# A change to a kernel

A Trainium2 kernel in Tile. Each change is traced through the code before it is run; then its result is given, and at the end why.

## The inputs

From the reference program:

~~~python
D_MODEL = 1024
BATCH = 1
SEQ = 2048
DEPTH = 1
CHUNK = 64
POOL_WIDTH = D_MODEL // 2
POOL_GROUPS = 4
POOL_GROUP_DIM = POOL_WIDTH // POOL_GROUPS
POOL_WINDOWS = (2, 4, 8, 16)
CONV_WIDTH = D_MODEL // 2
CONV_K = 31
D_FF = 4 * D_MODEL
IN_COLS = POOL_WIDTH + 2 * CONV_WIDTH + 2 * D_MODEL
EPS = 1e-6
kernel_name = "hybrid_pool_conformer_conv_gated_block"
_drawn_inputs = setup_inputs
def setup_inputs(seed: int = 0) -> dict:
    key = jax.random.key(seed)
    ks = jax.random.split(key, 20)
    L, D = DEPTH, D_MODEL
    nrm = lambda k, shape, fan_in: jax.random.normal(k, shape, jnp.float32) * (fan_in ** -0.5)
    gain = lambda k, shape: 1.0 + 0.05 * jax.random.normal(k, shape, jnp.float32)
    return {
        "x": jax.random.normal(ks[0], (BATCH, SEQ, D), jnp.float32),
        "norm_mix_pre": gain(ks[1], (L, D)),
        "w_in": nrm(ks[2], (L, D, IN_COLS), D),
        "pool_w": nrm(ks[3], (L, POOL_GROUPS, POOL_GROUP_DIM, POOL_GROUP_DIM), POOL_GROUP_DIM),
        "pool_scale": gain(ks[4], (L, POOL_WIDTH)),
        "w_pool_out": nrm(ks[5], (L, POOL_WIDTH, D), POOL_WIDTH),
        "conv_w": nrm(ks[6], (L, CONV_K, CONV_WIDTH), CONV_K),
        "conv_b": 0.02 * jax.random.normal(ks[7], (L, CONV_WIDTH), jnp.float32),
        "conv_ln_g": gain(ks[8], (L, CONV_WIDTH)),
        "conv_ln_b": 0.02 * jax.random.normal(ks[9], (L, CONV_WIDTH), jnp.float32),
        "w_conv_out": nrm(ks[10], (L, CONV_WIDTH, D), CONV_WIDTH),
        "w_o": nrm(ks[11], (L, D, D), D),
        "norm_mix_post": gain(ks[12], (L, D)),
        "norm_mlp_pre": gain(ks[13], (L, D)),
        "w_up": nrm(ks[14], (L, D, D_FF), D),
        "w_down": nrm(ks[15], (L, D_FF, D), D_FF),
        "norm_mlp_post": gain(ks[16], (L, D)),
    }
def setup_inputs(seed=0):
    import zlib
    import numpy as np
    out = dict(_drawn_inputs(seed))
    spreads = {}
    factors = {'conv_b': 3.583, 'conv_ln_b': 6.818}
    for name, (base, spread) in spreads.items():
        noise = np.random.default_rng([zlib.crc32(name.encode()), seed]).standard_normal(out[name].shape)
        drawn = base * np.exp(spread * noise) if base else spread * noise
        out[name] = __import__('jax').numpy.asarray(drawn.astype(out[name].dtype))
    for name, factor in factors.items():
        out[name] = (out[name] * factor).astype(out[name].dtype)
    return out
~~~

## The kernel

This version passes the check below. Parts that the changes do not touch are left out, as marked.

~~~python
from contextlib import ExitStack, contextmanager
import concourse.bass as bass
import concourse.tile as tile
from concourse import mybir
from concourse._compat import with_exitstack
from concourse.masks import make_identity
F32 = mybir.dt.float32
F32R = mybir.dt.float32r
I32 = mybir.dt.int32
AF = mybir.ActivationFunctionType
ALU = mybir.AluOpType
NOSYNC = mybir.DependencyInfo(mybir.DependencyClass.NoSync, mybir.DependencyReason.SCHED_ONLY)
P = 128
D = 1024
SEQ = 2048
T = 512
TB = 1024
NB = SEQ // TB
DC = D // P
CPS = DC // 2
CW = 512
CC = CW // P
TAPS = 31
DFF = 4096
SLABS = DFF // D
WINDOWS = (2, 4, 8, 16)
HALO = 16
# ... lines 28 to 35 left out
C_LG = 16
C_LB = 20
C_POST = 24
C_MPRE = 32
# ... lines 40 to 48 left out
def f32(ap):
    return ap.bitcast(F32)
# ... lines 51 to 64 left out
):
    nc = tc.nc
    def pool(name, bufs, stack=ctx, **kw):
        return stack.enter_context(tc.tile_pool(name=name, bufs=bufs, **kw))
    PS = dict(space=bass.MemoryType.PSUM)
# ... lines 70 to 76 stand in the diff
    ps_mm = pool("psmm", 3, **PS)
    ps_rb = pool("psrb", 2, **PS)
    seq = [0]
    def nm(s):
        seq[0] += 1
        return f"{s}_{seq[0]}"
    def mk(pl, tag, dt=F32, shape=(P, TB)):
        return pl.tile(list(shape), dt, tag=tag, name=nm(tag))
    def dram(tag, shape=(P, TB), dt=F32):
        return p_dram.tile(list(shape), dt, tag=nm(tag), name=nm(tag))
    def two(ap):
        return ap.rearrange("p (c t) -> p c t", c=2)
    def per_token(ap):
        return ap.unsqueeze(1).to_broadcast([P, 2, T])
    def add(o, a, b):
        return nc.vector.tensor_tensor(o, a, b, op=ALU.add)
    def sub(o, a, b):
        return nc.vector.tensor_tensor(o, a, b, op=ALU.subtract)
    def mul(o, a, b):
        return nc.vector.tensor_tensor(o, a, b, op=ALU.mult)
    def load(o, src):
        return nc.sync.dma_start(o, src)
# ... lines 99 to 104 left out
    def ordered(i):
        to = marks.get(mybir.EngineType.PE)
        if to is not None:
            tc.add_manual_dep(i.ins, to.name, NOSYNC, reason="main line")
        return i
    @contextmanager
    def behind():
        traced = nc.cur_bb.bb.instructions
        last, at = traced[-1], dict(marks)
        yield
        start = next(k for k in reversed(range(len(traced))) if traced[k] is last) + 1
        for i in traced[start:]:
            to = at.get(i.engine, at.get(mybir.EngineType.PE))
            if to is not None:
                tc.add_manual_dep(i, to.name, NOSYNC, reason="background")
    cst = p_const.tile([P, NCONST], F32, tag="cst", name="cst")
    ident = p_const.tile([P, P], F32, tag="ident", name="ident")
    make_identity(nc, ident)
    ones = p_const.tile([P, P], F32R, tag="ones", name="ones")
    nc.gpsimd.memset(f32(ones), 1.0)
    inv_d = p_const.tile([P, 1], F32, tag="invd", name="inv_d")
# ... lines 126 to 133 stand in the diff
    ud = [dram("ud", (P, HALO + SEQ)) for _ in range(CC)]
    def clear_halos():
        for c in range(CC):
            load(vd[c][:, : TAPS - 1], zero)
            load(ud[c][:, :HALO], zero[:, :HALO])
    sad, sbd, mad, x1d = (
        {(b, c, t): dram(tag) for b in range(NB) for c in range(CPS) for t in (0, 1)}
        for tag in ("sad", "sbd", "mad", "x1d")
    )
    yd, zd, mxd = (
        {(b, c, p): dram(tag, dt=dt) for b in range(NB) for c in range(CC) for p in parts}
        for tag, dt, parts in (("yd", F32, (0,)), ("zd", F32, (0, 1)), ("mxd", F32, (0, 1)))
    )
    fd, lod = {}, {}
    def col(i):
        return cst[:, i : i + 1]
    def split(src, pl, tag):
        hi = mk(pl, tag, F32R)
        lo = mk(pl, tag, F32R)
        nc.scalar.copy(hi, src)
        sub(lo, src, f32(hi))
        return hi, lo
    def split_w(src, n=TB, low=None):
        hi = mk(p_wh, "wh", F32R)
        lo = mk(p_wl, "wl", F32R)
        nc.scalar.copy(hi[:, :n], src[:, :n])
        if low is None:
            sub(lo[:, :n], src[:, :n], f32(hi[:, :n]))
        else:
            load(f32(lo), low)
        return hi, lo
    ahead = [AHEAD]
    def load_w(src, n=TB):
        with tc.high_priority(offset=ahead[0]):
            raw = mk(p_wr, "wr")
            load(raw[:, :n], src)
            return split_w(raw, n)
    def passes(n):
        order = [(0, k, p) for k in range(n - 1) for p in (0, 1)]
        order += [(1, k, 0) for k in range(n - 1)]
        return order + [(0, n - 1, 0), (0, n - 1, 1), (1, n - 1, 0)]
    def matmuls(ps, w, at, rhs, start=True, stop=True, main=True):
        order = passes(len(rhs))
        for n, (wp, k, xp) in enumerate(order):
            i = nc.tensor.matmul(
                ps,
                w[wp][:, (at + k) * P : (at + k + 1) * P],
                rhs[k][xp],
                start=start and n == 0,
                stop=stop and n == len(order) - 1,
                skip_group_check=True,
            )
            if main and n == 0:
                ordered(i)
        return i
    def psum(lab):
        return ps_mm.tile([P, TB], F32, tag="mm", name=nm(lab))
    def cell_rhs(cells):
        return [
            tuple(part[:, c * T : (c + 1) * T] for part in cell) for cell in cells for c in (0, 1)
        ]
    def product(ps, w, cells, start=True, stop=True):
        rhs = cell_rhs(cells)
        i = [matmuls(ps[:, q * T : (q + 1) * T], w, 4 * q, rhs, start, stop) for q in (0, 1)]
        mark(i[1])
    kept = {}
    def weight_parts(src, key, b, keep, raw):
        s = {}
        def get(q):
            if q not in raw:
                raw[q] = mk(p_wr, "wr")
                load(raw[q], src[q])
            return raw[q]
        def minus(a, b, op=sub):
            o = mk(p_ws, "ws")
            op(o, a, b)
            return o
        def source(i):
# ... lines 212 to 220 stand in the diff
                s[1] = minus(get(2), get(3), add)
            if i == 6:
                s[2] = minus(s[1], get(0))
                return s[2]
            if i == 5:
                return s[1]
            return minus(get(1), s[2])
        def save(i, what, tile):
            kept[key, i, what] = dram("kept")
# ... lines 230 to 235 stand in the diff
                save(i, "low", w[1])
                if keep == "sums" and i not in (1, 2, 4):
                    save(i, "sum", t)
            return w
        return part
    later, due = [], []
    def flush():
        while due:
            load(*due.pop())
        due.extend(later)
        later.clear()
    def token_parts(ops, raw, pl, tag, tmp):
        def minus(a, b):
            o = mk(*tmp)
            sub(o, a, b)
            return o
        J = (0, 1)
        B = [(0, 0), (1, 0)], [(0, 1), (1, 1)], [(2, 0), (3, 0)], [(2, 1), (3, 1)]
        def both(i, cells):
            ops[i] = []
# ... lines 256 to 258 left out
        t1, t2 = {}, {}
# ... lines 260 to 269 left out
        yield from both(3, lambda j: raw(*B[3][j]))
        yield from both(7, lambda j: minus(raw(2 + j, 1), raw(j, 1)))
        yield from both(4, lambda j: minus(raw(2 + j, 0), t2[j]))
    class Parts:
        def __init__(self, gen):
            self.ops = {}
# ... lines 276 to 281 stand in the diff
            return self.ops[i]
    class Octet:
        def __init__(self, src, u, b, parts, sink, lab, keep=None, raw=None):
            self.parts, self.sink, self.lab = parts, sink, lab
            self.raw = raw or {}
            self.weight = weight_parts(src[u], (lab, u), b, keep, self.raw)
            self.ps = {}
        def held(self, ps):
# ... lines 290 to 296 stand in the diff
            acc = {1: "x", 2: "z", 6: "x", 5: "y", 7: "x", 3: "y", 4: "x"}[i]
            if i in (1, 2, 5):
                self.ps[acc] = psum(self.lab)
            ps = self.ps[acc]
            product(ps, w, cells, start=i in (1, 2, 5), stop=i in (2, 3, 4))
            flush()
# ... lines 303 to 309 stand in the diff
                self.s5 = self.held(ps)
            elif i == 7:
                self.sink(1, 1, ps, self.s5)
            elif i == 3:
                self.sink(0, 1, ps, self.s6)
            else:
                self.sink(1, 0, ps, None)
            bg()
    def run_octets(octets, bg):
# ... lines 319 to 325 stand in the diff
    def small(tag, n, dt=F32):
        return mk(p_sm, tag, dt, (P, 2 * G))[:, :n]
    def root_acc(st, ss, inv_n, at=0, start=None, stop=True):
        for g in range(G):
            nc.tensor.matmul(
                st[:, at + g : at + g + 1], ss[:, g * P : (g + 1) * P], inv_n,
# ... lines 332 to 340 left out
    def root_dve(st, q=None):
# ... lines 342 to 347 left out
        else:
            t = sm("s1")
            mul(t, st, q)
            t2 = sm("s2")
# ... lines 352 to 358 left out
        for _ in range(3):
# ... lines 360 to 376 left out
        for i, part in enumerate((yh, yl)):
# ... lines 378 to 385 left out
        rb = mk(ps_rb, "rb", F32, (P, T))
# ... lines 387 to 393 left out
        with tc.high_priority(offset=URGENT):
            return spread_pe(spread_dve(root_dve(st), tmp))
    def spread_steps(y, tmp, lag, got):
        halves = range(y.shape[1] // G)
# ... lines 398 to 401 left out
    def inv_rms_steps(ss, inv_n, tmp, lag, got):
        st = root_pe(*ss, inv_n=inv_n)
        yield lag
        yield from spread_steps(root_dve(st), tmp, lag, got)
    class Squares:
        def __init__(self, tmp):
            self.tmp, self.ss = tmp, None
        def add(self, src, scale=1.0):
            sq = mk(*self.tmp)
            nc.scalar.activation(sq, src, AF.Square, scale=scale)
            if self.ss is None:
                self.ss = sq
            else:
                add(self.ss, self.ss, sq)
        def total(self):
            o = self.ss[:, :T]
            add(o, o, self.ss[:, T:])
            return o
# ... lines 420 to 426 stand in the diff
    p_v = pool("pv", 2, early)
    BIG, TR = (p_big, "big"), (p_tr, "tr")
    W = HALO + TB
    def tr(dt=F32):
        return mk(*TR, dt)
    def window(n=TB):
        return mk(p_v, "v", F32, (P, n))
    ORDER_X = tuple((c, t) for t in (0, 1) for c in (0, 1, 2, 3))
    def gained(dst, src, gain, c):
        for i in (0, 1):
            s = slice(i * T, (i + 1) * T)
            nc.scalar.activation(dst[:, s], src[:, s], AF.Copy, scale=col(gain + 2 * c + i))
    def lazily(make):
        kept = {}
        def get(c, t):
            if (c, t) not in kept:
                kept[c, t] = make(c, t)
            return kept[c, t]
        return get
    def load_x(b, x, keys=ORDER_X):
# ... lines 447 to 450 left out
    def squares_of(x, t, st):
        for c in range(CPS):
            sq = tr()
# ... lines 454 to 462 left out
        with tc.high_priority(offset=URGENT):
# ... lines 464 to 476 left out
    def second_half():
        with tc.high_priority(offset=URGENT):
            sq = Squares(TR)
            for c in range(CPS):
                sq.add(x0[c, 1])
            ss = sq.total()
            for c in range(CPS):
                gained(x0[c, 1], x0[c, 1], C_PRE, c)
        def rest():
# ... lines 486 to 492 left out
        return rest()
    def first_parts(ops):
        def make(c, t):
            with tc.high_priority(offset=URGENT):
                mul(two(x0[c, t]), two(x0[c, t]), per_token(r0[t]))
            return x0[c, t]
# ... lines 499 to 505 stand in the diff
                x = tr()
                load(x, xt[b, c, t])
                yield 1
                sq.add(x)
            yield 1
            ss = sq.total()
# ... lines 512 to 518 stand in the diff
        r = r_in[b]
        def make(c, t):
            gained(x[c, t], x[c, t], C_PRE, c)
            mul(two(x[c, t]), two(x[c, t]), per_token(r[:, t * T : (t + 1) * T]))
            return x[c, t]
        yield from token_parts(ops, lazily(make), *BIG, TR)
# ... lines 525 to 530 left out
    def glu(b, parts, raw=(None, None)):
        def one(u):
            sg = {}
            def sink(m, t, ps, s):
                g = block_out(ps, s)
                if m == 0:
                    sg[t] = g if s is not None else tr()
                    mark(nc.scalar.activation(sg[t], g, AF.Sigmoid))
                else:
                    sg[t, 1] = g
                if t in sg and (t, 1) in sg:
                    o = sg[t]
                    mul(o, o, sg[t, 1])
                    for i in (0, 1):
                        at = TAPS - 1 + b * TB + t * T
                        load(vd[2 * u + i][:, at : at + T], o[:, i * T : (i + 1) * T])
            return Octet(w_in, u, b, parts, sink, "glu", "sums", raw[u])
        return [one(0), one(1)]
    def pool_in(b, parts):
        def sink(m, t, ps, s):
            o = block_out(ps, s)
            if o is ps:
                o = tr()
                mark(nc.scalar.copy(o, ps))
            for i in (0, 1):
                at = HALO + b * TB + t * T
                load(ud[2 * m + i][:, at : at + T], o[:, i * T : (i + 1) * T])
        return [Octet(w_in, 2, b, parts, sink, "pool", "sums")]
    def gate(b, parts, at, to, lab, keep):
        def one(u):
            def sink(m, t, ps, s):
                g = block_out(ps, s)
                o = tr() if g is ps else g
                mark(nc.scalar.activation(o, g, AF.Sigmoid))
                store(to[b, u + 2 * m, t], o)
# ... lines 566 to 572 stand in the diff
            return v
        v = None
        for c in groups:
            if v is None:
                v = get(c)
                yield 1
            nv = None
            acc = mk(p_y, "y")
            for k in range(TAPS):
                wk = col(C_CW + c * TAPS + k)
                if k == 0:
                    nc.vector.tensor_scalar(
                        acc, v[:, :TB], wk, col(C_CB + c), op0=ALU.mult, op1=ALU.add
                    )
                else:
# ... lines 588 to 594 stand in the diff
            if c == 0:
                sums[b] = mk(p_ss, "sm")
                nc.vector.tensor_copy(sums[b], acc)
            else:
                add(sums[b], sums[b], acc)
            load(yd[b, c, 0], acc)
            yield
# ... lines 602 to 661 stand in the diff
            load(u, ud[g][:, HALO + b * TB : HALO + b * TB + TB])
            return s, u
        s, u = get(0)
        yield 1
        for g in range(CC):
# ... lines 667 to 673 stand in the diff
            if b == 0:
                mul(
                    s[:, HALO : HALO + w],
                    s[:, HALO : HALO + w],
                    cst[:, C_CNT + g * HALO : C_CNT + g * HALO + w],
                )
            nc.vector.scalar_tensor_tensor(
# ... lines 681 to 695 stand in the diff
                lo, ps, col(C_PSC + g), f32(hi), op0=ALU.mult, op1=ALU.subtract
            )
            yield
            load(mxd[b, g, 0], f32(hi))
            load(mxd[b, g, 1], f32(lo))
            yield
    def fetch(d, b):
        cells = []
        for c in range(CC):
            hl = mk(*BIG, F32R), mk(*BIG, F32R)
# ... lines 706 to 709 left out
    def fetch_spread(d, b):
        homes = [BIG] * CC + [(p_ws, "ws")] * 2 + [TR] * 2
        cells = {}
        for n, (p, c) in enumerate((p, c) for p in (0, 1) for c in range(CC)):
            cells[c, p] = mk(*homes[n], F32R)
            load(f32(cells[c, p]), d[b, c, p])
        return [(cells[c, 0], cells[c, 1]) for c in range(CC)]
    def half(cells, t):
        return [tuple(p[:, t * T : (t + 1) * T] for p in hl) for hl in cells]
    def ahead_by_one(keys, fetch_one):
        nxt = fetch_one(keys[0])
        for i, k in enumerate(keys):
            cur = nxt
            if i + 1 < len(keys):
                nxt = fetch_one(keys[i + 1])
            yield k, cur
    def branch_a(b, mixed, bg):
        def gate_of(k):
            sg = tr()
            load(sg, sad[(b, *k)])
            return sg
        keys = [(c, t) for c in range(CPS) for t in (0, 1)]
        for (c, t), sg in ahead_by_one(keys, gate_of):
            if t == 0:
                w = load_w(w_po[c])
            ps = psum("A")
            for q in (0, 1):
                i = matmuls(ps[:, q * T : (q + 1) * T], w, CC * q, half(mixed, t))
            mark(i)
            with tc.high_priority(offset=URGENT):
                mark(mul(sg, ps, sg))
            load(mad[b, c, t], sg)
            bg()
    def merge(b, bg):
        z = fetch(zd, b)
        merged = {}
        def gate_of(k):
            sg, ma = tr(), tr()
# ... lines 748 to 756 stand in the diff
                i = matmuls(ps[:, q * T : (q + 1) * T], w, CC * q, half(z, t))
            mark(i)
            mark(mul(sg, ps, sg))
            add(sg, sg, ma)
            merged[c, t] = split(sg, *BIG)
# ... lines 762 to 770 stand in the diff
                ws = [load_w(w_o[2 * c + i]) for i in (0, 1)]
                for t in ts:
                    ps = psum("wo")
                    for i in (0, 1):
                        i_mm = matmuls(
                            ps[:, i * T : (i + 1) * T], ws[i], 0,
                            cell_rhs([merged[k, t] for k in range(CPS)]),
                        )
                    mark(i_mm)
                    o[c, t] = mk(*BIG)
# ... lines 781 to 791 stand in the diff
                    load(x[c, t], xt[b, c, t])
            def roots(ts=ts, sq=sq):
                def got(k, rb):
                    rbs[ts[k]] = rb
                with tc.high_priority(offset=URGENT):
                    ss = [sq[t].total() for t in ts]
                    st = root_pe(*ss, inv_n=inv_d)
                    y = root_dve(st)
                    g = spread_steps(y, TR, 1, got)
                    next(g)
# ... lines 802 to 814 stand in the diff
            sq = Squares(buf)
            for c in range(0, CPS, 2):
                x = [mk(*buf) for _ in (0, 1)]
                for i in (0, 1):
                    load(x[i], x1d[b, c + i, t])
# ... lines 820 to 823 left out
            ss = sq.total()
# ... lines 825 to 830 left out
        q = p_const.tile([P, 2 * G], F32, tag=f"q{b}", name=f"q{b}")
        mul(q, r, r)
        for t in (0, 1):
            q2[b, t] = q[:, t * G : (t + 1) * G]
        yield
# ... lines 836 to 841 stand in the diff
                    mark(add(o, ps, s))
                    ps = o
                mark(nc.scalar.activation(o, ps, AF.Relu))
                nc.scalar.activation(o, o, AF.Square)
                f[m, t] = o
# ... lines 847 to 866 stand in the diff
            return Octet(w_up, u, b, parts, sink, "up")
        return [one(u) for u in range(2 * SLABS)]
    def chain_of(*gens):
        for g in gens:
            yield from g
    class Lane:
        def __init__(self, rate, *gens):
            self.rate, self.gens, self.credit, self.wait = rate, list(gens), 0, 0
# ... lines 875 to 887 left out
        def empty(self):
            with behind():
                for g in self.gens:
                    drain(g)
            self.gens = []
    lanes = []
    def bg():
        with behind():
            for lane in lanes:
                lane()
    def drain(gen):
        for _ in gen:
            pass
    def empty():
        for lane in lanes:
            lane.empty()
        lanes.clear()
    def run(*octets):
        run_octets([o for group in octets for o in group], bg)
# ... lines 907 to 909 left out
    ahead[0] = 45
    parts = Parts(first_parts)
    lanes += [Lane(1, rest0)]
    o1, o2 = glu(0, parts, first_raw)
    tail = Lane(1.9, conv_steps(0, (0,)))
    stats = Lane(1, in_stats(1))
    def then(f, o, at=4):
        was = o.run
        def run(i, *a):
            was(i, *a)
            if i == at:
                f()
        o.run = run
        return o
    def after_glu():
# ... lines 925 to 931 stand in the diff
        [then(after_glu, o1), then(lambda: lanes.append(stats), o2)],
        [then(more, pi)],
        gate(0, parts, 3, sad, "ga", "lows"),
        gate(0, parts, 5, sbd, "gb", "sums"),
    )
    stats.empty()
    rest = tail.gens
    mixed = fetch(mxd, 0)
# ... lines 940 to 968 stand in the diff
        if n[0] <= 3:
            with behind():
# ... lines 971 to 982 stand in the diff
    empty()
    early.close()
    p_fo = pool("pfo", 5)
# ... lines 986 to 993 stand in the diff
    DOWN_LAST = (1, 6, 5, 3, 7, 4, 2)
    wsum, lows = {}, {}
    def last_weights():
        def fetch_one(k):
            o, i = k
            got = [fo()]
# ... lines 1000 to 1005 left out
        keys = [(o, i) for o in (0, 1) for i in DOWN]
        for (o, i), got in ahead_by_one(keys, fetch_one):
# ... lines 1008 to 1029 left out
    def weights_down(s):
        raw = lambda o, q: w_down[2 * s + o, q]
        held = {}
        def get(o, q):
            t = mk(p_wr, "wr")
            load(t, raw(o, q))
            return t
        def source(i, o):
            if i == 5:
                t = held[o] = mk(p_ws, "ws")
                add(t, get(o, 2), get(o, 3))
                return t
            if i == 6:
                t = held[o]
                sub(t, t, get(o, 0))
                return t
            if i == 3:
                t = held[o]
                sub(t, get(o, 1), t)
                return t
            if i == 7:
                t = mk(p_ws, "ws")
                sub(t, get(o, 0), get(o, 2))
                return t
            return get(o, {1: 0, 2: 1, 4: 3}[i])
        def part(i, o):
            with tc.high_priority(offset=AHEAD):
                if s < LAST:
                    return split_w(source(i, o))
                if (i, o) in wsum:
                    t = mk(p_wr, "wr")
                    load(t, wsum[i, o])
                else:
                    t = source(i, o)
                hi, lo = mk(p_wh, "wh", F32R), mk(p_wl, "wl", F32R)
                nc.scalar.copy(hi, t)
# ... lines 1066 to 1072 stand in the diff
            2: ((1, 0), None),
            6: ("t2", None),
            4: ((1, 0), "t2"),
# ... lines 1076 to 1082 stand in the diff
        with tc.high_priority(offset=AHEAD):
# ... lines 1084 to 1093 stand in the diff
                        fd[b, u, "t2"] = dram("fd")
                        load(fd[b, u, "t2"], t)
                    else:
                        sub(t, t, t2)
                hi, lo = fo(F32R), tr(F32R)
                nc.scalar.copy(hi, t)
# ... lines 1100 to 1102 left out
    def down_product(s, i, b, w, cells):
        for o in (0, 1):
            ps = psum("down")
            product(ps, w[o], cells)
            if s == 0:
                acc[i, o, b] = mk(*BIG)
                mark(nc.scalar.copy(acc[i, o, b], ps))
            elif s < LAST:
                a = acc[i, o, b]
# ... lines 1112 to 1123 stand in the diff
        c00, c01, c10, c11 = (acc[k, o, b] for k in (2, 3, 4, 5))
        def to(c, what):
            mark(add(c, c, what))
        if i == 1:
            u[o] = mk(*BIG)
            mark(nc.scalar.copy(u[o], ps))
# ... lines 1130 to 1150 left out
    class Finish:
# ... lines 1152 to 1195 left out
        def at_end(self):
            with tc.high_priority(offset=URGENT):
                st = root_psum()
                root_acc(st, self.ss, inv_d, start=True, stop=False)
                for c in self.order[2:]:
                    y = self.ready[c]
                    sq = tr()
# ... lines 1203 to 1211 left out
                self.rb = spread_pe(dg)
                for c in self.order:
                    self.finish(c)
    fin = {(b, t): Finish(b, t) for b in range(NB) for t in (0, 1)}
    jobs = [(s, i, b) for s in range(LAST) for i in DOWN for b in range(NB)]
    jobs += [(LAST, i, b) for b in range(NB) for i in DOWN_LAST]
# ... lines 1218 to 1224 stand in the diff
    nxt = got[0]
    for n, (s, i, b) in enumerate(jobs):
        if s < LAST and i == DOWN[0] and b == 0:
            part = weights_down(s)
# ... lines 1229 to 1245 stand in the diff
    import numpy as np
    import concourse.bacc as bacc
    from concourse.bass_utils import run_bass_kernel_spmd
# ... lines 1249 to 1252 left out
    def pairs(w):
# ... lines 1254 to 1282 left out
    arrays = {
        "xt": g["x"].reshape(NB, 2, T, CPS, 2, P).transpose(0, 3, 1, 5, 4, 2).reshape(NB, CPS, 2, P, TB),
        "w_in": octets(g["w_in"], IN_OCTS),
        "w_pool": g["pool_w"].transpose(1, 0, 2).reshape(P, CW),
        "w_po": pairs(g["w_pool_out"]).reshape(4, P, D),
        "w_co": pairs(g["w_conv_out"]).reshape(4, P, D),
        "w_o": tiles(g["w_o"]).reshape(8, P, D),
        "w_up": octets(g["w_up"], up_octs),
        "w_down": np.concatenate([octets(w, ((0, 2), (1, 3))) for w in g["w_down"].reshape(4, D, D)]),
# ... lines 1292 to 1298 stand in the diff
        block_kernel(tc, *args)
    r = run_bass_kernel_spmd(nc, [arrays], core_ids=[0])
    y = np.asarray(r.results[0]["out"]).reshape(NB, CPS, 2, P, 2, T)
    return y.transpose(0, 2, 5, 1, 4, 3).reshape(1, SEQ, D)
~~~

## The check

Each version is built for the chip and then run in the instruction-level simulator with its race detector on. The run must end, and the outputs must be finite and agree with the reference within bounds. A version can fail by a data race, a semaphore race, a deadlock, NaN or inf, wrong values, a read of memory that it has not written, or a refusal by the build. The simulator fills memory that was never written with NaN and refuses most reads of bytes that still belong to an earlier tile. Tile gives a tile its slot at its first write; tiles of one tag take their slots in the order in which the code first writes them, while other ready work may be reordered; a deadlock over slots is found when the kernel is built.

## Change 1, to the kernel above

~~~diff
--- before.py
+++ after.py
@@ -70,7 +70,7 @@
     p_const = pool("const", 1)
     p_dram = pool("dram", 1, space=bass.MemoryType.DRAM)
     p_sm = pool("psm", 4)
-    p_wr = pool("pwr", 5)
+    p_wr = pool("pwr", 4)
     p_ws = pool("pws", 2)
     p_wh = pool("pwh", 3)
     p_wl = pool("pwl", 3)
@@ -126,8 +126,6 @@
     nc.gpsimd.memset(inv_d, 1.0 / D)
     inv_c = p_const.tile([P, 1], F32, tag="invc", name="inv_c")
     nc.gpsimd.memset(inv_c, 1.0 / CW)
-    mean_c = p_const.tile([P, P], F32R, tag="meanc", name="mean_c")
-    nc.gpsimd.memset(f32(mean_c), 1.0 / CW)
     zero = p_const.tile([P, TAPS - 1], F32, tag="zero", name="zero")
     nc.gpsimd.memset(zero, 0.0)
     vd = [dram("vd", (P, TAPS - 1 + SEQ)) for _ in range(CC)]
@@ -212,9 +210,10 @@
             if i in (1, 2, 4):
                 return get({1: 0, 2: 1, 4: 3}[i])
             if (key, i, "sum") in kept and b:
-                t = mk(p_wr, "wr")
-                load(t, kept[key, i, "sum"])
-                return t
+                if ("s", i) not in raw:
+                    raw["s", i] = mk(p_wr, "wr")
+                    load(raw["s", i], kept[key, i, "sum"])
+                return raw["s", i]
             if i == 7:
                 return minus(get(0), get(2))
             if i in (5, 6) and 1 not in s:
@@ -230,6 +229,12 @@
             later.append((kept[key, i, what], f32(tile)))
         def part(i):
             with tc.high_priority(offset=ahead[0]):
+                for q in {1: (0,), 2: (1,), 4: (3,), 7: (0, 2), 5: (2, 3), 6: (2, 3, 0), 3: (1,)}[i]:
+                    if (key, i, "sum") not in kept or not b:
+                        get(q)
+                if (key, i, "sum") in kept and b:
+                    source(i)
+            with tc.high_priority(offset=40):
                 t = source(i)
                 w = split_w(t, low=kept[key, i, "low"] if keep and b else None)
             if keep and not b:
@@ -276,6 +281,10 @@
             self.gen = gen(self.ops)
         def step(self):
             next(self.gen, None)
+        def some(self, raw, n):
+            self.raw = raw
+            for _ in range(n):
+                self.step()
         def need(self, i):
             while len(self.ops.get(i, ())) < 2:
                 next(self.gen)
@@ -290,7 +299,7 @@
             s = tr()
             mark(nc.scalar.copy(s, ps))
             return s
-        def run(self, i, then, bg):
+        def run(self, i, then, bg, hold=False):
             w, cells = self.weight(i), self.parts.need(i)
             if then is not None:
                 self.parts.need(then)
@@ -303,7 +312,7 @@
             if i == 1:
                 self.s1 = self.held(ps)
             elif i == 2:
-                self.sink(0, 0, ps, self.s1)
+                self.sink(0, 0, self.held(ps) if hold else ps, self.s1)
             elif i == 6:
                 self.s6 = self.held(ps)
             elif i == 5:
@@ -319,7 +328,7 @@
         jobs = [(octets[k], i) for k, i in START]
         jobs += [(o, i) for o in octets[2:] for i in ORDER]
         for n, (o, i) in enumerate(jobs):
-            o.run(i, jobs[n + 1][1] if n + 1 < len(jobs) else None, bg)
+            o.run(i, jobs[n + 1][1] if n + 1 < len(jobs) else None, bg, n == 3)
             if n == 3:
                 o.raw.clear()
     G = T // P
@@ -420,7 +429,7 @@
     def none():
         pass
     p_big = pool("pbig", 28)
-    p_tr = pool("ptr", 8)
+    p_tr = pool("ptr", 9)
     early = ExitStack()
     p_y = pool("py", 1, early)
     p_ss = pool("pss", 1, early)
@@ -499,7 +508,7 @@
         return token_parts(ops, lazily(make), *BIG, TR)
     r_in = {}
     def in_stats(b):
-        r = mk(p_ss, "r")
+        r = mk(p_ss, "r", F32, (P, W))[:, :TB]
         for t in (0, 1):
             sq = Squares(TR)
             for c in range(CPS):
@@ -512,7 +521,7 @@
             yield 3
             def got(_, rb):
                 nc.scalar.copy(r[:, t * T : (t + 1) * T], rb)
-            yield from inv_rms_steps([ss], inv_d, TR, 3, got)
+            yield from inv_rms_steps([ss], inv_d, TR, 4, got)
         r_in[b] = r
     def input_parts(b, ops):
         x = load_x(b, {})
@@ -566,7 +575,7 @@
             return Octet(w_in, at + u, b, parts, sink, lab, keep)
         return [one(0), one(1)]
     sums = {}
-    def conv_steps(b, groups):
+    def conv_steps(b, groups, ahead=True):
         def get(c):
             v = window(TAPS - 1 + TB)
             load(v, vd[c][:, b * TB : b * TB + TAPS - 1 + TB])
@@ -588,7 +597,7 @@
                     nc.vector.scalar_tensor_tensor(
                         acc, v[:, k : k + TB], wk, acc, op0=ALU.mult, op1=ALU.add
                     )
-                if k == 15 and c != groups[-1]:
+                if ahead and k == 15 and c != groups[-1]:
                     nv = get(c + 1)
                 yield
             v = nv
@@ -602,60 +611,59 @@
     def norm_steps(b, lag):
         sh, sl = split(sums[b], *TR)
         yield 3
-        mu = mk(p_y, "y")
+        mu = mk(p_ss, "r", F32, (P, W))[:, :TB]
         y = {}
         def prefetch(c):
-            y[c] = window()
+            y[c] = tr()
             load(y[c], yd[b, c, 0])
+        prefetch(0)
         for t in (0, 1):
             s = slice(t * T, (t + 1) * T)
             rb = mk(ps_rb, "rb", F32, (P, T))
-            nc.tensor.matmul(rb, mean_c, sh[:, s], start=True, stop=False)
-            nc.tensor.matmul(rb, mean_c, sl[:, s], start=False, stop=True)
-            nc.scalar.copy(mu[:, s], rb)
-            prefetch(t)
+            nc.tensor.matmul(rb, ones, sh[:, s], start=True, stop=False)
+            nc.tensor.matmul(rb, ones, sl[:, s], start=False, stop=True)
+            nc.scalar.activation(mu[:, s], rb, AF.Copy, scale=1.0 / CW)
         yield 1
         ss = mk(p_ss, "sm")
-        sq = {}
         for c in range(CC):
+            if c + 1 < CC:
+                prefetch(c + 1)
             sub(y[c], y[c], mu)
             load(yd[b, c, 0], y[c])
-            sq[c] = ss if c == 0 else tr()
-            nc.scalar.activation(sq[c], y[c], AF.Square)
-            if c + 2 < CC:
-                prefetch(c + 2)
-            if c > 1:
-                add(ss, ss, sq[c - 1])
+            sq = ss if c == 0 else tr()
+            nc.scalar.activation(sq, y[c], AF.Square)
             yield 1
-        add(ss, ss, sq[CC - 1])
+            if c:
+                add(ss, ss, sq)
         yield lag
-        r = mk(p_ss, "r")
+        r = mk(p_ss, "r", F32, (P, W))[:, :TB]
         halves = [ss[:, t * T : (t + 1) * T] for t in (0, 1)]
         def got(t, rb):
             nc.scalar.copy(r[:, t * T : (t + 1) * T], rb)
-            prefetch(t)
         yield from inv_rms_steps(halves, inv_c, TR, lag, got)
+        prefetch(0)
         yield 1
-        hl = {}
-        for c in range(CC + 1):
-            if c < CC:
-                mul(y[c], y[c], r)
-                sg, ln = tr(), tr()
-                nc.scalar.activation(sg, y[c], AF.Sigmoid, scale=col(C_LG + c), bias=col(C_LB + c))
-                nc.scalar.activation(ln, y[c], AF.Identity, scale=col(C_LG + c), bias=col(C_LB + c))
-                if c + 2 < CC:
-                    prefetch(c + 2)
-            if c:
-                for i, part in enumerate(hl):
-                    load(zd[b, c - 1, i], f32(part))
-                yield
-            if c < CC:
-                yield 1
-                mul(ln, ln, sg)
-                hl = split(ln, *TR)
-                yield
-    def pool_steps(b):
-        pw = []
+        for c in range(CC):
+            if c + 1 < CC:
+                prefetch(c + 1)
+            mul(y[c], y[c], r)
+            sg = tr()
+            nc.scalar.activation(sg, y[c], AF.Sigmoid, scale=col(C_LG + c), bias=col(C_LB + c))
+            nc.scalar.activation(y[c], y[c], AF.Identity, scale=col(C_LG + c), bias=col(C_LB + c))
+            yield 1
+            mul(y[c], y[c], sg)
+            hi, lo = split(y[c], *TR)
+            yield 1
+            load(zd[b, c, 0], f32(hi))
+            load(zd[b, c, 1], f32(lo))
+            yield
+    pw = [p_const.tile([P, CW], F32R, tag=f"pw{i}", name=f"pw{i}") for i in (0, 1)]
+    def pool_weight():
+        raw = mk(p_wr, "wr")[:, :CW]
+        load(raw, w_pool)
+        nc.scalar.copy(pw[0], raw)
+        sub(pw[1], raw, f32(pw[0]))
+    def pool_steps(b, alone):
         def get(g):
             s, u = window(W), tr()
             load(s, ud[g][:, b * TB : b * TB + W])
@@ -667,7 +675,7 @@
             w, m = WINDOWS[g], 1
             while m < w:
                 lo = HALO - (w - 2 * m)
-                s2 = window(W)
+                s2 = window(W) if alone or m in (2, 8) else mk(p_ss, "r", F32, (P, W))
                 add(s2[:, lo:], s[:, lo:], s[:, lo - m : W - m])
                 s, m = s2, 2 * m
                 yield
@@ -681,15 +689,13 @@
                 u, s[:, HALO:], 1.0 / w, u, op0=ALU.mult, op1=ALU.subtract
             )
             hl = split(u, *TR)
-            if not pw:
-                pw.append(load_w(w_pool, CW))
             if g + 1 < CC:
                 s, u = get(g + 1)
-            yield 2
+            yield 3
             ps = psum("mix")
             for t in (0, 1):
                 h = slice(t * T, (t + 1) * T)
-                matmuls(ps[:, h], pw[0], g, [tuple(p[:, h] for p in hl)], main=False)
+                matmuls(ps[:, h], pw, g, [tuple(p[:, h] for p in hl)], main=False)
             hi, lo = tr(F32R), tr(F32R)
             nc.scalar.activation(hi, ps, AF.Copy, scale=col(C_PSC + g))
             nc.vector.scalar_tensor_tensor(
@@ -748,9 +754,9 @@
             load(sg, sbd[(b, *k)])
             load(ma, mad[(b, *k)])
             return sg, ma
-        keys = [(c, t) for c in range(CPS) for t in (1, 0)]
+        keys = [(c, t) for c in range(CPS) for t in (0, 1)]
         for (c, t), (sg, ma) in ahead_by_one(keys, gate_of):
-            if t == 1:
+            if t == 0:
                 w = load_w(w_co[c])
             ps = psum("B")
             for q in (0, 1):
@@ -762,9 +768,16 @@
             bg()
         return merged
     q2 = {}
-    def out_proj(b, merged, halves, bg, early=none):
+    def out_proj(b, merged, halves, bg, made, early=none):
         o, x, rbs = {}, {}, {}
         chain = None
+        def make(c, t):
+            mul(two(o[c, t]), two(o[c, t]), per_token(rbs[t]))
+            add(x[c, t], x[c, t], o[c, t])
+            load(x1d[b, c, t], x[c, t])
+            gained(o[c, t], x[c, t], C_MPRE, c)
+            return o[c, t]
+        raw = lazily(make)
         for ts in halves:
             sq = {t: Squares(TR) for t in ts}
             for c in range(CPS):
@@ -781,11 +794,12 @@
                     sq[t].add(ps)
                     gained(o[c, t], ps, C_POST, c)
                     bg()
+                    if (c, t) == (2, 1):
+                        early()
                     if chain is not None:
                         with behind():
-                            next(chain, None)
-            if ts == halves[-1]:
-                early()
+                            if next(chain, 0) == 0 and c >= 2:
+                                made(raw, 2)
             for t in ts:
                 for c in range(CPS):
                     x[c, t] = mk(*BIG)
@@ -802,13 +816,7 @@
                 yield 1
                 drain(g)
             chain = roots()
-        def make(c, t):
-            mul(two(o[c, t]), two(o[c, t]), per_token(rbs[t]))
-            add(x[c, t], x[c, t], o[c, t])
-            load(x1d[b, c, t], x[c, t])
-            gained(o[c, t], x[c, t], C_MPRE, c)
-            return o[c, t]
-        return chain, lazily(make)
+        return chain
     def mlp_scale(b, buf):
         st = None
         for t in (0, 1):
@@ -836,6 +844,7 @@
     def mlp_up(b, parts):
         def one(u):
             f = {}
+            late = b or u >= 2 * SLABS - 2
             def sink(m, t, ps, s):
                 o = tr()
                 if s is not None:
@@ -847,20 +856,20 @@
                 def keep(i, cell, how=load):
                     fd[b, u, i] = dram("fd")
                     how(fd[b, u, i], cell)
-                if (m, t) != (0, 1) or not b:
+                if (m, t) != (0, 1) or not late:
                     keep((m, t), o, store)
                 if len(f) == 3 and (1, 0) not in f:
                     d = tr()
                     sub(d, f[1, 1], f[0, 1])
                     keep("t3", d)
-                    if b:
+                    if late:
                         sub(f[0, 1], f[0, 1], f[0, 0])
                         keep("t1", f[0, 1])
-                    if b or u >= 6:
+                    if late:
                         e = f["e"] = tr()
                         add(e, d, f[0, 0])
                         keep("t2", e)
-                if b and (m, t) == (1, 0):
+                if late and (m, t) == (1, 0):
                     h = tr()
                     sub(h, o, f["e"])
                     keep("t4", h)
@@ -925,7 +934,8 @@
         ahead[0] = AHEAD
         lanes.append(tail)
     def more():
-        tail.gens.append(chain_of(pool_steps(0), conv_steps(0, (1, 2, 3))))
+        pool_weight()
+        tail.gens.append(chain_of(pool_steps(0, True), conv_steps(0, (1, 2, 3), False)))
         tail.rate = 2.2
     pi = pool_in(0, parts)[0]
     run(
@@ -940,29 +950,39 @@
     parts = Parts(lambda ops: input_parts(1, ops))
     lanes.clear()
     branch_a(0, mixed, parts.step)
-    lanes += [Lane(3.3, *rest, norm_steps(0, 1), pool_steps(1))]
+    done = set()
+    def marked(gen, k):
+        yield from gen
+        done.add(k)
+    def behind_all(gen, *ks):
+        while not done.issuperset(ks):
+            yield 1
+        yield from gen
+    rest = [marked(chain_of(*rest), "conv")]
+    lanes += [Lane(3.2, *rest, marked(norm_steps(0, 1), "norm"))]
+    def pooling():
+        lanes.append(Lane(1.5, marked(pool_steps(1, False), "pool")))
+        lanes.append(Lane(2.0, behind_all(conv_steps(1, (0, 1, 2, 3)), "conv", "pool")))
+    g1 = glu(1, parts), gate(1, parts, 3, sad, "ga", "lows")
     run(
-        pool_in(1, parts),
-        glu(1, parts),
-        gate(1, parts, 3, sad, "ga", "lows"),
+        [then(pooling, pi)],
+        g1[0],
+        g1[1],
         gate(1, parts, 5, sbd, "gb", "sums"),
     )
+    conv1 = lanes.pop()
     empty()
-    lanes += [Lane(1, conv_steps(1, (0, 1, 2, 3)))]
+    conv1.rate = 0.5
+    lanes.append(conv1)
     merged = merge(0, bg)
     fetched = []
-    conv1 = lanes[0]
-    conv1.rate = 6
-    calls = [0]
-    def paced():
-        calls[0] += 1
-        if calls[0] == 7:
-            conv1.rate = 0
-        bg()
-    chain, raw = out_proj(0, merged, ((0, 1),), paced, lambda: fetched.extend(fetch_spread(mxd, 1)))
+    conv1.rate = 2
+    parts = Parts(lambda ops: token_parts(ops, lambda c, t: parts.raw(c, t), *BIG, TR))
+    chain = out_proj(
+        0, merged, ((0,), (1,)), bg, parts.some, lambda: fetched.extend(fetch_spread(mxd, 1))
+    )
     lanes.clear()
     mixed = fetched
-    parts = Parts(lambda ops: token_parts(ops, raw, *BIG, TR))
     n = [0]
     def step():
         n[0] += 1
@@ -971,12 +991,13 @@
                 next(chain, None)
         else:
             parts.step()
+    parts.need(2)
     branch_a(1, mixed, step)
     conv1.rate = 1.2
     conv1.gens.append(norm_steps(1, 2))
     lanes.append(conv1)
     def faster():
-        conv1.rate = 2.5
+        conv1.rate = 2.4
     octs = mlp_up(0, parts)
     then(faster, octs[0])
     run(octs)
@@ -986,8 +1007,8 @@
     def fo(dt=F32):
         return mk(p_fo, "fo", dt)
     merged = merge(1, none)
-    chain, raw = out_proj(1, merged, ((0,), (1,)), none)
-    parts = Parts(lambda ops: token_parts(ops, raw, *BIG, TR))
+    parts = Parts(lambda ops: token_parts(ops, lambda c, t: parts.raw(c, t), *BIG, TR))
+    chain = out_proj(1, merged, ((0,), (1,)), none, parts.some)
     acc = {}
     LAST = SLABS - 1
     DOWN = (5, 6, 1, 3, 7, 4, 2)
@@ -1066,7 +1087,7 @@
                 load(f32(lo), lows[i, o])
                 return hi, lo
         return part
-    def token_cells(s, i, b):
+    def token_cells(s, i, b, home=TR):
         a, m = {
             7: ("t3", None),
             1: ((0, 0), None),
@@ -1076,7 +1097,7 @@
             5: ((0, 1), (0, 0)),
             3: ((1, 1), None),
         }[i]
-        if b and m is not None:
+        if (b or s == LAST) and m is not None:
             a, m = {4: "t4", 5: "t1"}[i], None
         if i == 6 and not b and s < LAST:
             a, m = "t3", (0, 0)
@@ -1084,10 +1105,10 @@
             cells = []
             for j in (0, 1):
                 u = 2 * s + j
-                t = tr()
+                t = mk(*home)
                 load(t, fd[b, u, a])
                 if m is not None:
-                    t2 = tr()
+                    t2 = mk(*home)
                     load(t2, fd[b, u, m])
                     if i == 6:
                         add(t, t, t2)
@@ -1112,12 +1133,11 @@
                 mark(add(a, a, ps))
             else:
                 last_product(i, o, b, ps)
-                bg()
-    def recombine(b):
-        for o in (0, 1):
-            a = {i: acc[i, o, b] for i in DOWN}
-            for to, of in ((2, 1), (1, 6), (7, 1), (4, 7), (1, 5), (3, 1), (5, 7)):
-                add(a[to], a[to], a[of])
+            bg()
+    def recombine(b, pairs):
+        for to, of in pairs:
+            for o in (0, 1):
+                add(acc[to, o, b], acc[to, o, b], acc[of, o, b])
                 yield
     u = {}
     def last_product(i, o, b, ps):
@@ -1218,7 +1238,7 @@
     lanes += [Lane(1, chain), Lane(1, scales(), last_weights())]
     octs = mlp_up(1, parts)
     got = []
-    then(lambda: got.append(token_cells(*jobs[0])), octs[-1], 7)
+    then(lambda: got.append(token_cells(*jobs[0], BIG)), octs[-1], 5)
     run(octs)
     empty()
     part = {}
@@ -1229,17 +1249,21 @@
         if s == LAST and i == DOWN_LAST[0]:
             part = weights_down(s)
             if b == 0:
-                lanes += [Lane(2, recombine(1)), Lane(2, fin[0, 1].steps(2), fin[0, 0].steps(2))]
+                lanes += [Lane(2, fin[0, 1].steps(2), fin[0, 0].steps(2))]
             else:
                 lanes += [Lane(2, fin[1, 1].steps(2)), Lane(2, fin[1, 0].first_squares())]
         if s == LAST or b == 0:
             w = [part(i, o) for o in (0, 1)]
         cells = nxt
         if n + 1 < len(jobs):
-            nxt = token_cells(*jobs[n + 1])
+            nxt = token_cells(*jobs[n + 1], BIG if n < 4 else TR)
         down_product(s, i, b, w, cells)
-        if (s, i, b) == (LAST - 1, DOWN[-1], 0):
-            drain(recombine(0))
+        if s == LAST - 1 and i == 1:
+            lanes.append(Lane(1, recombine(b, ((2, 1), (1, 6), (7, 1), (1, 5), (3, 1)))))
+        if s == LAST - 1 and i == 7:
+            lanes.append(Lane(1, recombine(b, ((4, 7), (5, 7)))))
+        if (s, i, b) == (LAST - 1, DOWN[-1], 1):
+            empty()
     fin[1, 0].at_end()
     empty()
 def kernel(**inputs):
@@ -1292,7 +1316,7 @@
         "params": params,
     }
     arrays = {k: np.ascontiguousarray(a) for k, a in arrays.items()}
-    nc = bacc.Bacc("TRN2", target_bir_lowering=False, num_devices=1, dynamic_dma_scratch_size=1024)
+    nc = bacc.Bacc("TRN2", target_bir_lowering=False, num_devices=1, dynamic_dma_scratch_size=256)
     args = [nc.dram_tensor(k, a.shape, F32, kind="ExternalInput").ap() for k, a in arrays.items()]
     args.append(nc.dram_tensor("out", (NB, CPS, 2, P, TB), F32, kind="ExternalOutput").ap())
     with tile.TileContext(nc) as tc:
~~~

### Trace

1. The hunks in order.
   - `pwr` goes from 5 to 4 slots.
   - `mean_c` goes.
   - Kept weight sums are cached in `raw["s", i]`.
   - `part` loads raw weights ahead of its split.
   - `Parts.some` is new; `hold` copies PSUM out at job 3.
   - `ptr` goes from 8 to 9.
   - Tag `r` becomes (P, 1040); the lag in `in_stats` goes from 3 to 4.
   - `conv_steps` gets `ahead`.
   - `norm_steps` uses `ones` with a 1/512 scale, and `tr` for `y`.
   - `pw` becomes two constants filled by `pool_weight`; `pool_steps` gets `alone`.
   - `merge` order is flipped; `out_proj` takes `made`.
   - `mlp_up` uses `late`; `more` calls `pool_weight`.
   - The second-block schedule is rewritten around `pooling`, `pi` and `g1`.
   - `token_cells` gets `home`; `recombine` is split into pairs.
   - DMA scratch goes from 1024 to 256.

2. Space. The large tags before `early.close()` are wr 4, ws 2, wh 3, wl 3, big 28, tr 9, y 1, sm 1, r 1 and v 2. That is 54 slots of 4096 = 221184 bytes, plus 64 more for each of r and two v, so 221376. Of 229376, 8000 remain. The constants are `ident` 512, `ones` 512, two scalars of 32, `zero` 128, `pw` 2 x 2048 = 4096, two `q` of 32, and `cst`, whose width `NCONST` is left out (about 240 columns, 960 bytes). That is about 6340. Scratch takes 256, leaving about 1400 for `psm`, whose tags at 4 x 32 bytes each are partly left out. The total cannot be closed exactly, but nothing printed exceeds it.

3. `norm_steps` mean. `ones` holds 1.0 and is F32R, so the two matmuls sum `sh` and `sl` over 128 partitions, and `AF.Copy, scale=1.0 / CW` gives the same mean as before. ScalarE may read PSUM. The second `load` of `yd[b, c, 0]` stores `y - mu`, and `prefetch(0)` after the spread reads it back through Tile's tracked DRAM tile. This closes.

4. `pool_weight`. `load(raw, w_pool)` fills 512 columns, ScalarE writes `pw[0]`, and VectorE writes `pw[1]`. `more` traces this before `pool_steps(0, True)`, so the matmuls `w[wp][:, (at + k) * P : ...]` have a writer. The operands are SBUF and F32R. It takes one wr slot, to be checked against four.

5. Four wr slots within one ordinary octet, b = 0: part 1 takes raw 0, part 2 raw 1, and part 6 raw 2 and 3. Raw 0 and 2 serve until part 7, raw 1 until 3, raw 3 until 4. Four tiles fit when nothing reads them later. For two interleaved octets, `o.raw.clear()` at job 3 drops that octet's pair before further loads. `START` is left out, but four suffice for that pattern.

6. The second block. The old run began with `pool_in(1, parts)`. The new one has `[then(pooling, pi)]`. Which object is `pi`? The only assignment printed is `pi = pool_in(0, parts)[0]`, before the first `run`. From there to the second `run` every line is printed: `stats.empty()`, `rest`, `mixed`, then the hunk with `parts = Parts(...)`, `branch_a`, `done`, the helpers and `g1`. None rebinds `pi`. So `pi` is still block 0's octet, with block 0's `parts` and its own `raw` dictionary.

7. What does running it again trace? `pi` was in `octets[2:]` in the first run, so the clear at job 3 did not touch it: `raw` still maps 0, 1, 2, 3 to the four wr tiles loaded there. Its closure has `b` = 0, so the kept-sum path is off. In the second run part 1 calls `get(0)`, finds `q` in `raw`, loads nothing, and `split_w` reads the old tile. Part 2 reads old raw 1, and parts 7 and 4 read raw 2 and 3.

8. Does this only compute stale data, or does it hold slots? Tile releases a tile after all its accessors, and the second-run reads are accessors. Hence the old wr tiles stay live from the first run to the second. Between them the trace writes new wr tiles: first `raw = mk(p_wr, "wr")` in `pool_weight`, called when `pi` finishes i = 4, then the raw weights of four gate octets. All four slots are held, so the w_pool load has no slot.

9. Could the second-run readers be pulled forward to free the slots? Their split writes new `wh` and `wl` tiles, and tiles of one tag are first written in code order. The gates' wh tiles come before, and those wait for the gates' wr loads, which wait for the slots. The circle closes. If the unseen `START` made job 3 belong to `pi`, raw would be cleared there, but parts 1 and 2 would still read old raw 0 and 1 if they come before it; two slots would remain, and a gate octet needs four tiles live at part 6.

10. The same in `pbig`. `pi.parts.need(i)` returns cached `self.ops[i]`: seven operands of two cells, apparently hi and lo each (the splitting lines are left out), so 28 tiles in 28 slots. `mixed = fetch(mxd, 0)` needs eight of them before the second run. A second circle stands if so.

11. Behind that, no block-1 `pool_in` sink writes `ud` from column `HALO + TB` on, although `pool_steps(1, False)` loads it. That would be a read of unwritten DRAM, but only in the simulator, after the build.

12. The rest, briefly. `late` applies to u = 6, 7 in block 0, and `s == LAST` covers u = 6, 7, so `t1`, `t4` and the skipped (0, 1) agree. `recombine` pairs follow products 1 and 7, and (4, 7), (5, 7) use finished sums. `out_proj`'s `early` fires at (2, 1), and `parts.some` sets `raw` before stepping.

13. Weighing. The stale `pi` is certain from printed lines. It keeps wr slots live across octets that need all four, so the scheduler should find the slot cycle during the build. The unwritten `ud` columns rank second because they need a run. The forecast is a deadlock.

Verdict before the run: it deadlocks (chance of passing: 3 in 100).

### Result

The version deadlocked.

~~~text
DeadlockException: Deadlock detected!
Tile ws_463_1171 (needed by I-1172, InstTensorTensor from kernel.py::94) is waiting for a slot of tag 'ws' of pool 'pws' (bufs=2); all of that tag's slots are held by ws_442_1085, ws_443_1087.
Tile wr_485_1291 (needed by I-1292, InstDMACopy from kernel.py::98) is waiting for a slot of tag 'wr' of pool 'pwr' (bufs=4); all of that tag's slots are held by wr_422_998, wr_431_1038, wr_440_1081, wr_441_1083.
If the tiles on a line above must be live at the same time, raise bufs= for their tag or give some of them another tag.
  line 1322, in kernel: with tile.TileContext(nc) as tc:
~~~

## Trying a fix

Steps 6 to 9 found it. Likely wr_422, wr_431, wr_440 and wr_441 are stale `pi`'s four raw weights, ws_442 its `s[1]`, ws_443 its `s[2]`; ws_463 and wr_485 are later claims. The second run needs a block-1 octet; no other printed run reuses one.

~~~diff
--- before.py
+++ after.py
@@ -964,4 +964,5 @@
         lanes.append(Lane(1.5, marked(pool_steps(1, False), "pool")))
         lanes.append(Lane(2.0, behind_all(conv_steps(1, (0, 1, 2, 3)), "conv", "pool")))
+    pi = pool_in(1, parts)[0]
     g1 = glu(1, parts), gate(1, parts, 3, sad, "ga", "lows")
     run(
~~~

Block 0's octet now has its last weight reader in the first run, so its `wr` and `ws` slots free. The new octet has its own `raw`, takes block 1's `parts`, and writes the `ud` columns that `pool_steps(1, False)` loads. A second fault may have been hidden: pooling and `norm_steps` now share the one `r` slot, and the space total is not closed. Their printed readers need few `tr` tiles, so a pass is likely. Chance of passing: 87 in 100.

The patched version passed the check.

The run confirms that a block-1 octet removes the slot cycle, and that no second fault stops the check. It was not run on a chip. It does not show which tile each message name is; the cause marks that as likely. The patch cures the fault for the check and gives up no part of the change. No run tested the change's other hunks alone.

## Why change 1 failed

Block 0's octet is traced twice with its `s` dictionary, as well as `raw`, still filled. On the second trip `1 not in s` is false, so parts 6 and 5 read the old `s[1]`, which stays live until then. In the first trip part 7 (`minus(get(0), get(2))`) and part 3 (`minus(get(1), s[2])`) each write a new ws tile; `ORDER`, which says which comes first, is not printed. One slot holds `s[1]`; the other holds `s[2]`, which part 3 must read while it writes its own tile. Two slots face three live tiles.

The deciding rule comes from the code, the check's text and the message: a tile keeps its slot until its last reader, and tiles of one tag are first written in code order. The kernel before the change was safe because it built `pool_in(1, parts)` inside `run`, with empty dictionaries and block 1's operands.

On a chip. The build stops while the instructions are being ordered, so no program exists and nothing reaches a chip.

The trace in hindsight. Step 6 decided it: no printed line rebinds `pi`. Steps 7 to 9 followed the reuse through `raw` and the wr slots, though the stuck parts of the first trip alone would hold those tiles too. They overlooked that `s` is kept as well, so the ws wait, already met in the first trip, went unnamed.

Step 2 is false in one number: `window(TAPS - 1 + TB)` makes a `v` tile of 1054 columns, 4216 bytes, so each of the two v slots is at least 120 bytes over 4096, not 64. The 54 slots take at least 221488 bytes, not 221376, and at most 7888 remain, not 8000; the step also rested on a guessed `NCONST`. The patched version built, so the space suffices.

Step 5 and part of step 9 left the unseen `START` open; the result does not need it. Step 10's circle in `pbig` was not tested alone, and the message does not list it. Step 11's unwritten `ud` columns were never reached in a run; the patched version lacks that fault, since its block-1 `pool_in` writes them.

To carry over. When a schedule rewrite passes a named octet instead of a fresh constructor call, find the last binding of that name, then check every cache its closures keep, `s` as well as `raw`, against the slot count of each tag.
